# A change to a kernel

A Trainium2 kernel in Tile for eight cores. Each change is traced through the code before it is run; then its result is given, and at the end why.

## The inputs

From the reference program:

~~~python
D_MODEL = 1024
BATCH = 1
SEQ = 512
DEPTH = 1
MEM_LEN = 256
N_BRANCH = 3
MIX_W = D_MODEL // 2
CONV_K = 3
SB_HEADS = 8
SB_HEAD_DIM = MIX_W // SB_HEADS
SB_BLOCK = 128
RET_HEADS = 4
RET_HEAD_DIM = MIX_W // RET_HEADS
RET_CHUNK = 128
XA_HEADS = 4
XA_HEAD_DIM = D_MODEL // XA_HEADS
D_FF = 4 * D_MODEL
ROPE_BASE = 10000.0
EPS = 1e-6
SPLIT_POINTS = tuple(MIX_W * i for i in range(1, 11))
IN_COLS = 10 * MIX_W + N_BRANCH * D_MODEL
kernel_name = "hybrid_gated_conv_stickbreak_retention_block"
_drawn_inputs = setup_float32
def setup_float32(seed: int = 0) -> dict:
    key = jax.random.key(0)
    ks = jax.random.split(key, 20)
    f32 = jnp.float32
    def nrm(k, shape, scale):
        return jax.random.normal(k, shape, f32) * scale
    return {
        "x": nrm(ks[0], (BATCH, SEQ, D_MODEL), 1.0),
        "mem": nrm(ks[1], (BATCH, MEM_LEN, D_MODEL), 1.0),
        "norm_mix_g": 1.0 + nrm(ks[2], (DEPTH, D_MODEL), 0.02),
        "w_in": nrm(ks[3], (DEPTH, D_MODEL, IN_COLS), D_MODEL ** -0.5),
        "b_gate": nrm(ks[4], (DEPTH, N_BRANCH, D_MODEL), 0.02),
        "conv_w": nrm(ks[5], (DEPTH, CONV_K, MIX_W), CONV_K ** -0.5),
        "conv_b": nrm(ks[6], (DEPTH, MIX_W), 0.02),
        "ret_norm_g": 1.0 + nrm(ks[7], (DEPTH, MIX_W), 0.02),
        "w_branch": nrm(ks[8], (DEPTH, N_BRANCH, MIX_W, D_MODEL), MIX_W ** -0.5),
        "w_o": nrm(ks[9], (DEPTH, D_MODEL, D_MODEL), D_MODEL ** -0.5),
        "norm_xa_g": 1.0 + nrm(ks[10], (DEPTH, D_MODEL), 0.02),
        "norm_mem_g": 1.0 + nrm(ks[11], (DEPTH, D_MODEL), 0.02),
        "w_xq": nrm(ks[12], (DEPTH, D_MODEL, D_MODEL), D_MODEL ** -0.5),
        "w_xkv": nrm(ks[13], (DEPTH, D_MODEL, 2 * D_MODEL), D_MODEL ** -0.5),
        "w_xo": nrm(ks[14], (DEPTH, D_MODEL, D_MODEL), D_MODEL ** -0.5),
        "norm_mlp_g": 1.0 + nrm(ks[15], (DEPTH, D_MODEL), 0.02),
        "w_up": nrm(ks[16], (DEPTH, D_MODEL, D_FF), D_MODEL ** -0.5),
        "w_down": nrm(ks[17], (DEPTH, D_FF, D_MODEL), D_FF ** -0.5),
        "final_g": 1.0 + nrm(ks[18], (D_MODEL,), 0.02),
    }
def setup_float32(seed=0):
    import zlib
    import numpy as np
    out = dict(_drawn_inputs(seed))
    spreads = {}
    factors = {'b_gate': 8.0,
     'conv_b': 5.815,
     'ret_norm_g': 8.0,
     'norm_xa_g': 8.0,
     'norm_mem_g': 8.0,
     'norm_mlp_g': 9.959,
     'final_g': 8.51}
    for name, (base, spread) in spreads.items():
        noise = np.random.default_rng([zlib.crc32(name.encode()), seed]).standard_normal(out[name].shape)
        drawn = base * np.exp(spread * noise) if base else spread * noise
        out[name] = __import__('jax').numpy.asarray(drawn.astype(out[name].dtype))
    for name, factor in factors.items():
        out[name] = (out[name] * factor).astype(out[name].dtype)
    return out
def setup_inputs():
    return {k: jnp.asarray(v).astype(jnp.bfloat16) for k, v in setup_float32(0).items()}
~~~

## The kernel

This version passes the check below.

~~~python
import math
import numpy as np
import ml_dtypes
import concourse.bass as bass
from concourse import mybir
BF = mybir.dt.bfloat16
FH = mybir.dt.float16
F32 = mybir.dt.float32
AF = mybir.ActivationFunctionType
ALU = mybir.AluOpType
AX = mybir.AxisListType
G8 = [list(range(8))]
EPS = 1e-6
bf16 = ml_dtypes.bfloat16
def input_shard_spec():
    c = ("core_a", "core_b", "hbm")
    return {"w_up": (None, None, c), "w_down": (None, c, None)}
def _consts():
    ident = np.eye(128)
    rot = np.zeros((128, 128))
    for d in range(64):
        rot[d + 64, d] = -1.0
        rot[d, d + 64] = 1.0
    sel = np.zeros((128, 64))
    for d in range(64):
        sel[64 + d, d] = 1.0
    r = np.arange(128)
    negl = np.where(r[:, None] >= r[None, :], -1.0, 0.0)
    neg1 = -np.ones((128, 128))
    one = np.ones((128, 128))
    strict = np.where(r[:, None] < r[None, :], 1.0, 0.0)
    negbig = np.where(r[:, None] < r[None, :], 0.0, -1e30)
    cols = np.concatenate([ident, rot, sel, negl, neg1, one, strict, negbig], axis=1)
    pos = np.arange(512, dtype=np.float64)
    inv = 10000.0 ** (-np.arange(0, 128, 2, dtype=np.float64) / 128)
    ang = pos[:, None] * inv[None, :]
    cos = np.concatenate([np.cos(ang).T, np.cos(ang).T], 0)
    sin = np.concatenate([np.sin(ang).T, np.sin(ang).T], 0)
    rel = np.arange(512)[None, :] - r[:, None]
    dec = []
    for h in range(4):
        lg = math.log1p(-(2.0 ** (-5.0 - h)))
        dec.append(np.where(rel >= 0, np.exp(np.maximum(rel, 0) * lg), 0.0) * 128 ** -0.5)
    return cols.astype(bf16), np.concatenate([cos, sin], 1).astype(np.float16), np.stack(dec).astype(np.float32)
def kernel(tc, ins, outs):
    nc = tc.nc
    out = outs[0]
    mm = nc.tensor.matmul
    pid = nc.sync.partition_id()
    hd = nc.sync.snap(pid // 2)
    cols_np, tabs_np, dec_np = _consts()
    cdram = nc.inline_tensor(cols_np, name="ctab")
    tdram = nc.inline_tensor(tabs_np, name="rtab")
    ddram = nc.inline_tensor(dec_np, name="dtab")
    sbuf = tc.sbuf_pool(name="sb", bufs=1)
    psum = tc.psum_pool(name="ps", bufs=8)
    wkp = tc.sbuf_pool(name="wk", bufs=2)
    with sbuf as sb, psum as pp, wkp as wk:
        def PS(dt=F32, shape=None):
            if dt == F32:
                return pp.tile(shape or [128, 512], F32, tag="ps", name="ps")
            return pp.tile(shape or [128, 1024], dt, tag="ps", name="psb")
        share = dict(xt="t8a", mt="t8a", h3a="t8a", xxn="t8b", mxn="t8b", rd="t8b", hT="t8c", pd="t8c", wg="t8d", ya="t8d",
                     wb01="w16a", wmlp="w16a", wo="w16b", wxo="w16b", mT="t4a", uu="t4a")
        def T(name, shape, dt=FH):
            return sb.tile(shape, dt, name=name, tag=share.get(name, name))
        dma = nc.sync.dma_start
        xt = T("xt", [128, 4, 1024], BF)
        xr = ins["x"][0].rearrange("(i p) d -> p i d", p=128)
        for i in range(4):
            dma(out=xt[:, i, :], in_=xr[:, i, :])
        ct = T("ct", [128, cols_np.shape[1]], BF)
        dma(out=ct[:], in_=cdram[:, :])
        o = 0
        cdict = {}
        for nme, w in [("ident", 128), ("rot", 128), ("sel", 64), ("negl", 128), ("neg1", 128), ("one", 128), ("strict", 128), ("negbig", 128)]:
            cdict[nme] = ct[:, o:o + w]
            o += w
        ident, rot, sel, negl, neg1, one, strict, negbig = [cdict[k] for k in ("ident", "rot", "sel", "negl", "neg1", "one", "strict", "negbig")]
        vrow = T("vrow", [48, 128], BF)
        nc.vector.memset(vrow[:], 0.0)
        vd = nc.sync.dma_start
        for n, nm in enumerate(["norm_mix_g", "norm_mem_g", "norm_xa_g", "norm_mlp_g"]):
            vd(out=vrow[8 * n:8 * n + 8, :], in_=ins[nm].rearrange("o (k p) -> (o k) p", p=128))
        vd(out=vrow[32:40, :], in_=ins["final_g"].rearrange("(k p) -> k p", p=128))
        vd(out=vrow[40:43, :], in_=ins["b_gate"][0].rearrange("n (t p) -> (n t) p", p=128)[bass.ds(pid * 3, 3), :])
        vd(out=vrow[43:44, :], in_=ins["ret_norm_g"].rearrange("o (h p) -> (o h) p", p=128)[bass.ds(hd, 1), :])
        vd(out=vrow[44:47, 0:64], in_=ins["conv_w"][0][:, bass.ds(pid * 64, 64)])
        vd(out=vrow[47:48, 0:64], in_=ins["conv_b"][:, bass.ds(pid * 64, 64)])
        wr = ins["w_in"][0].rearrange("(k p) f -> p k f", p=128)
        wg = T("wg", [128, 8, 384], BF)
        dma(out=wg[:], in_=wr[:, :, bass.ds(pid * 384 + 5120, 384)])
        wrq = T("wrq", [128, 8, 128], BF)
        wrk = T("wrk", [128, 8, 128], BF)
        wrg = T("wrg", [128, 8, 128], BF)
        wv = T("wv", [128, 8, 192], BF)
        wsqk = T("wsqk", [128, 8, 128], BF)
        wcch = T("wcch", [128, 8, 128], BF)
        wcb = T("wcb", [128, 8, 64], BF)
        dma(out=wrg[:], in_=wr[:, :, bass.ds(hd * 128 + 512 * 9, 128)])
        dma(out=wsqk[:, :, 0:64], in_=wr[:, :, bass.ds(pid * 64 + 512 * 3, 64)])
        dma(out=wsqk[:, :, 64:128], in_=wr[:, :, bass.ds(pid * 64 + 512 * 4, 64)])
        dma(out=wv[:, :, 0:64], in_=wr[:, :, bass.ds(pid * 64 + 512 * 5, 64)])
        dma(out=wv[:, :, 64:192], in_=wr[:, :, bass.ds(hd * 128 + 512 * 8, 128)])
        dma(out=wrq[:], in_=wr[:, :, bass.ds(hd * 128 + 512 * 6, 128)])
        dma(out=wrk[:], in_=wr[:, :, bass.ds(hd * 128 + 512 * 7, 128)])
        tab = T("tab", [128, 2, 512])
        dma(out=tab[:].rearrange("p a b -> p (a b)"), in_=tdram[:, :])
        dec = T("dec", [128, 512], F32)
        dma(out=dec[:], in_=ddram[bass.ds(hd, 1), :, :].rearrange("o p f -> (o p) f"))
        dma(out=wcch[:, :, 0:64], in_=wr[:, :, bass.ds(pid * 64 + 512, 64)])
        dma(out=wcch[:, :, 64:128], in_=wr[:, :, bass.ds(pid * 64 + 1024, 64)])
        dma(out=wcb[:], in_=wr[:, :, bass.ds(pid * 64, 64)])
        mt = T("mt", [128, 2, 1024], BF)
        dma(out=mt[:], in_=ins["mem"][0].rearrange("(i p) d -> p i d", p=128))
        wkv = T("wkv", [128, 8, 2, 128], BF)
        kvr = ins["w_xkv"][0].rearrange("(k p) f -> p k f", p=128)
        dma(out=wkv[:, :, 0, :], in_=kvr[:, :, bass.ds(pid * 128, 128)])
        dma(out=wkv[:, :, 1, :], in_=kvr[:, :, bass.ds(pid * 128 + 1024, 128)])
        xo = T("xo", [64, 1024], BF)
        dma(out=xo[:], in_=ins["x"][0][bass.ds(pid * 64, 64), :])
        wb01 = T("wb01", [128, 8, 1024], BF)
        wbr = ins["w_branch"][0]
        dma(out=wb01[0:64, :, :], in_=wbr[0].rearrange("(r p) d -> p r d", p=64))
        dma(out=wb01[64:128, :, :], in_=wbr[1].rearrange("(r p) d -> p r d", p=64))
        wb2 = T("wb2", [128, 4, 1024], BF)
        dma(out=wb2[:], in_=wbr[2].rearrange("(r p) d -> p r d", p=128))
        wo = T("wo", [128, 8, 1024], BF)
        wxq = T("wxq", [128, 8, 1024], BF)
        for w, nm in [(wo, "w_o"), (wxq, "w_xq")]:
            dma(out=w[:], in_=ins[nm][0].rearrange("(k p) d -> p k d", p=128))
        junk = T("junk", [128, 512], BF)
        nc.vector.memset(junk[:], 0.0)
        jps = PS()
        for _ in range(14):
            mm(jps[:], lhsT=junk[:, 0:128], rhs=junk[:], start=True, stop=True)
        idh = T("idh", [128, 128])
        nc.vector.tensor_copy(idh[:], ident)
        nhalf = T("nhalf", [128, 8], F32)
        nc.vector.memset(nhalf[:], -0.5)
        vps = PS(BF)
        nc.tensor.transpose(vps[:, 0:48], vrow[:], ident[0:48, 0:48])
        vec = T("vec", [128, 48], F32)
        nc.vector.tensor_copy(vec[:], vps[:, 0:48])
        g_mix, g_mem, g_xa, g_mlp, g_fin = [vec[:, 8 * n:8 * n + 8] for n in range(5)]
        qsc = T("qsc", [128, 1], F32)
        nc.vector.memset(qsc[0:64, :], 0.125)
        nc.vector.memset(qsc[64:128, :], 1.0)
        epst = T("epst", [128, 1], F32)
        nc.vector.memset(epst[:], EPS)
        def norm_rows(src, nt, g, dst, name):
            ss = T(name + "ss", [128, nt], F32)
            rs = T(name + "rs", [128, nt], F32)
            xn = T(name + "xn", [128, nt, 1024])
            for i in range(nt):
                jk = wk.tile([128, 1024], BF, name="sqj")
                if i % 2 == 0:
                    nc.scalar.activation(jk[:], src[:, i, :], AF.Square, accum_out=ss[:, i:i + 1])
                else:
                    nc.vector.scalar_tensor_tensor(jk[:], src[:, i, :], 1.0, src[:, i, :], ALU.mult, ALU.mult, accum_out=ss[:, i:i + 1])
                nc.vector.tensor_scalar(rs[:, i:i + 1], ss[:, i:i + 1], 1.0 / 1024, EPS, ALU.mult, ALU.add)
                nc.gpsimd.tensor_tensor(rs[:, i:i + 1], rs[:, i:i + 1], nhalf[:, 0:1], ALU.pow)
                nc.vector.tensor_scalar(xn[:, i, :], src[:, i, :], rs[:, i:i + 1], None, ALU.mult)
            for k2 in range(4):
                tp = PS(FH)
                for kk in range(2):
                    k = 2 * k2 + kk
                    for i in range(nt):
                        c0 = kk * 512 + i * 128
                        nc.tensor.transpose(tp[:, c0:c0 + 128], xn[:, i, 128 * k:128 * k + 128], idh[:])
                for kk in range(2):
                    k = 2 * k2 + kk
                    s = tp[:, kk * 512:kk * 512 + nt * 128]
                    if kk == 0:
                        nc.scalar.activation(dst[:, k, :], s, AF.Copy, scale=g[:, k:k + 1])
                    else:
                        nc.vector.tensor_scalar(dst[:, k, :], s, g[:, k:k + 1], None, ALU.mult)
        hT = T("hT", [128, 8, 512])
        norm_rows(xt, 4, g_mix, hT, "x")
        gs = T("gs", [128, 8, 3, 64])
        gps = [PS() for _ in range(3)]
        for k in range(8):
            for t in range(3):
                mm(gps[t][:], lhsT=wg[:, k, 128 * t:128 * t + 128], rhs=hT[:, k, :], start=k == 0, stop=k == 7)
        for t in range(3):
            nc.scalar.activation(gs[:, :, t, :], gps[t][:].rearrange("p (s r) -> p s r", s=8), AF.Sigmoid, bias=vec[:, 40 + t:41 + t])
        gall = T("gall", [128, 8, 192])
        with tc.collective(replica_groups=G8, shared_outs=[gall[:]], sems=1, stream="a") as cc:
            n = cc.remote_dma_broadcast_einops(gall[:], gs[:].rearrange("p s t r -> p s (t r)"), remote_sem=cc.sems[0], rearrange="R p S f -> S p R f")
            cc.wait_inc(cc.sems[0], n, acquire=[gall[:]])
        def proj(w, m=128, o_=None):
            ps = o_ if o_ is not None else PS()[0:m, :]
            for k in range(8):
                mm(ps, lhsT=w[:, k, :], rhs=hT[:, k, :], start=k == 0, stop=k == 7)
            return ps
        rgp = proj(wrg)
        sig = T("sig", [128, 512])
        nc.scalar.activation(sig[:], rgp, AF.Sigmoid)
        sg = T("sg", [128, 512])
        nc.vector.scalar_tensor_tensor(sg[:], rgp, vec[:, 43:44], sig[:], ALU.mult, ALU.mult)
        nc.scalar.preload_act_table_set("natural_log_exp_and_others")
        qkp = proj(wsqk)
        qk = T("qk", [128, 512])
        nc.scalar.activation(qk[:], qkp, AF.Copy, scale=qsc[:])
        vsb = T("vsb", [128, 4, 64])
        vrt = T("vrt", [128, 4, 128])
        vmean = T("vmean", [128, 4], F32)
        for i in range(4):
            vp = PS()
            for k in range(8):
                mm(vp[:, 0:192], lhsT=hT[:, k, 128 * i:128 * i + 128], rhs=wv[:, k, :], start=k == 0, stop=k == 7)
            nc.vector.reduce_sum(vmean[:, i:i + 1], vp[:, 64:192], axis=AX.X)
            nc.vector.tensor_scalar(vmean[:, i:i + 1], vmean[:, i:i + 1], 1.0 / 128, None, ALU.mult)
            nc.vector.tensor_scalar(vrt[:, i, :], vp[:, 64:192], vmean[:, i:i + 1], None, ALU.subtract)
            nc.scalar.activation(vsb[:, i, :], vp[:, 0:64], AF.Copy)
        kps = PS()
        mm(kps[0:64, :], lhsT=sel, rhs=qk[:], start=True, stop=True)
        kT = T("kT", [64, 512])
        nc.vector.tensor_copy(kT[:], kps[0:64, :])
        br = T("br", [128, 8, 2, 64])
        zps, sps = [], []
        for i in range(4):
            W = 512 - 128 * i
            z = PS()
            mm(z[:, 0:W], lhsT=kT[:, 128 * i:128 * i + 128], rhs=qk[0:64, 128 * i:512], start=True, stop=False, skip_group_check=True)
            t_ = wk.tile([128, 512], F32, name="sbt")
            nc.scalar.activation(t_[:, 0:W], z[:, 0:W], AF.Abs)
            nc.scalar.activation(t_[:, 0:W], t_[:, 0:W], AF.Exp, scale=-1.0)
            nc.scalar.activation(t_[:, 0:W], t_[:, 0:W], AF.Ln, bias=1.0)
            s_ = T(f"sp{i}", [128, W])
            nc.vector.scalar_tensor_tensor(s_[:], z[:, 0:W], 0.0, t_[:, 0:W], ALU.max, ALU.add)
            nc.vector.tensor_tensor(s_[:, 0:128], s_[:, 0:128], strict, ALU.mult)
            zps.append(z)
            sps.append(s_)
        osb = PS()
        for i in reversed(range(4)):
            W = 512 - 128 * i
            z = zps[i]
            mm(z[:, 0:128], lhsT=ident, rhs=negbig, start=False, stop=False, skip_group_check=True)
            for j in range(i + 1, 4):
                mm(z[:, 128 * (j - i):W], lhsT=neg1, rhs=sps[j][:], start=False, stop=False, skip_group_check=True)
            mm(z[:, 0:W], lhsT=negl, rhs=sps[i][:], start=False, stop=True, skip_group_check=True)
        a_s = []
        for i in range(4):
            W = 512 - 128 * i
            a_ = T(f"a{i}", [128, W])
            nc.scalar.activation(a_[:], zps[i][:, 0:W], AF.Exp)
            a_s.append(a_)
        for i in range(4):
            mm(osb[64:128, 128 * i:512], lhsT=vsb[:, i, :], rhs=a_s[i][:], start=i == 0, stop=i == 3, skip_group_check=True)
        nc.vector.tensor_copy(br[64:128, :, 0, :], osb[64:128, :].rearrange("p (s r) -> p s r", s=8))
        qr = []
        for n, w in enumerate([wrq, wrk]):
            p_ = proj(w)
            b_ = wk.tile([128, 512], FH, name="rb")
            nc.scalar.activation(b_[:], p_, AF.Copy)
            rp = PS()
            mm(rp[:], lhsT=rot, rhs=b_[:], start=True, stop=True)
            t1 = wk.tile([128, 512], FH, name="rt1")
            nc.vector.tensor_tensor(t1[:], rp[:], tab[:, 1, :], ALU.mult)
            t2 = wk.tile([128, 512], FH, name="rt2")
            nc.vector.tensor_tensor(t2[:], b_[:], tab[:, 0, :], ALU.mult)
            q_ = T(f"qr{n}", [128, 512])
            nc.vector.tensor_tensor(q_[:], t1[:], t2[:], ALU.add)
            qr.append(q_)
        oret = PS()
        for j in range(4):
            W = 512 - 128 * j
            s_ = PS()
            mm(s_[:, 0:W], lhsT=qr[1][:, 128 * j:128 * j + 128], rhs=qr[0][:, 128 * j:512], start=True, stop=True)
            sm = wk.tile([128, 512], FH, name="sm")
            nc.vector.tensor_tensor(sm[:, 0:W], s_[:, 0:W], dec[:, 0:W], ALU.mult)
            mm(oret[:, 128 * j:512], lhsT=vrt[:, j, :], rhs=sm[:, 0:W], start=j == 0, stop=j == 3, skip_group_check=True)
        osq = T("osq", [128, 512], BF)
        nc.scalar.activation(osq[:], oret[:], AF.Square)
        varp = PS()
        mm(varp[:], lhsT=one, rhs=osq[:], start=True, stop=True)
        rsd = T("rsd", [128, 512], F32)
        nc.scalar.activation(rsd[:], varp[:], AF.Ln, scale=1.0 / 128, bias=epst[:])
        nc.scalar.activation(rsd[:], rsd[:], AF.Exp, scale=-0.5)
        nc.vector.tensor_tensor(rsd[:], rsd[:], sg[:], ALU.mult)
        nc.vector.tensor_tensor(br[:, :, 1, :], oret[:].rearrange("p (s r) -> p s r", s=8), rsd[:].rearrange("p (s r) -> p s r", s=8), ALU.mult)
        ccp = proj(wcch)
        cch = T("cch", [128, 512])
        nc.scalar.activation(cch[:], ccp, AF.Copy)
        cbp = proj(wcb, 64)
        chp = PS()
        mm(chp[0:64, :], lhsT=sel, rhs=cch[:], start=True, stop=True)
        u = T("u", [64, 514])
        nc.vector.memset(u[:, 0:2], 0.0)
        nc.vector.tensor_tensor(u[:, 2:514], chp[0:64, :], cch[0:64, :], ALU.mult)
        cv = T("cv", [64, 512], F32)
        nc.vector.tensor_scalar(cv[:], u[:, 0:512], vec[0:64, 44:45], vec[0:64, 47:48], ALU.mult, ALU.add)
        nc.vector.scalar_tensor_tensor(cv[:], u[:, 1:513], vec[0:64, 45:46], cv[:], ALU.mult, ALU.add)
        nc.vector.scalar_tensor_tensor(cv[:], u[:, 2:514], vec[0:64, 46:47], cv[:], ALU.mult, ALU.add)
        nc.vector.tensor_tensor(br[0:64, :, 0, :], cbp.rearrange("p (s r) -> p s r", s=8), cv[:].rearrange("p (s r) -> p s r", s=8), ALU.mult)
        ball = T("ball", [128, 8, 128])
        with tc.collective(replica_groups=G8, shared_outs=[ball[:]], sems=1, stream="b") as cc:
            n = cc.remote_dma_broadcast_einops(ball[:], br[:].rearrange("p s a r -> p s (a r)"), remote_sem=cc.sems[0], rearrange="R p S f -> S p R f")
            cc.wait_inc(cc.sems[0], n, acquire=[ball[:]])
        mT = T("mT", [128, 8, 256])
        norm_rows(mt, 2, g_mem, mT, "m")
        kvm = T("kvm", [128, 512])
        kp = PS()
        for k in range(8):
            mm(kp[:, 0:256], lhsT=wkv[:, k, 0, :], rhs=mT[:, k, :], start=k == 0, stop=k == 7)
        vp2 = PS()
        for i in range(2):
            for k in range(8):
                mm(vp2[:, 128 * i:128 * i + 128], lhsT=mT[:, k, 128 * i:128 * i + 128], rhs=wkv[:, k, 1, :], start=k == 0, stop=k == 7)
        nc.scalar.activation(kvm[:, 0:256], kp[:, 0:256], AF.Copy)
        nc.vector.tensor_copy(kvm[:, 256:512], vp2[:, 0:256])
        kv = T("kv", [128, 8, 512])
        with tc.collective(replica_groups=G8, shared_outs=[kv[:]], sems=1, stream="c") as cc:
            n = cc.remote_dma_broadcast_einops(kv[:], kvm[:], remote_sem=cc.sems[0], repeat="R p f -> S p R f")
            cc.wait_inc(cc.sems[0], n, acquire=[kv[:]])
        xoT = T("xoT", [128, 8, 64], BF)
        xp = PS(BF)
        for k in range(8):
            nc.tensor.transpose(xp[:, 64 * k:64 * k + 64], xo[:, 128 * k:128 * k + 128], ident[0:64, 0:64])
        nc.vector.tensor_copy(xoT[:].rearrange("p k r -> p (k r)"), xp[:, 0:512])
        ga = gall[:].rearrange("p r (t f) -> p (r t) f", t=3)
        up = [PS() for _ in range(3)]
        for j in range(8):
            js, jc = slice(64 * j, 64 * j + 64), slice(128 * j, 128 * j + 128)
            for r in range(8):
                mm(up[0][:, js], lhsT=wb01[0:64, r, jc], rhs=ball[0:64, r, 0:64], start=r == 0, stop=r == 7)
                mm(up[1][:, js], lhsT=wb01[64:128, r, jc], rhs=ball[64:128, r, 0:64], start=r == 0, stop=r == 7)
            for h in range(4):
                mm(up[2][:, js], lhsT=wb2[:, h, jc], rhs=ball[:, 2 * h, 64:128], start=h == 0, stop=h == 3)
        mg = T("mg", [128, 8, 64])
        tm = [T(f"tm{n}", [128, 8, 64]) for n in range(3)]
        for hf in range(2):
            hs = slice(4 * hf, 4 * hf + 4)
            for n in range(3):
                nc.vector.tensor_tensor(tm[n][:, hs, :], up[n][:].rearrange("p (j r) -> p j r", j=8)[:, hs, :], ga[:, 8 * n + 4 * hf:8 * n + 4 * hf + 4, :], ALU.mult)
            nc.vector.tensor_tensor(tm[0][:, hs, :], tm[0][:, hs, :], tm[1][:, hs, :], ALU.add)
            nc.vector.tensor_tensor(mg[:, hs, :], tm[0][:, hs, :], tm[2][:, hs, :], ALU.add)
        def lin(w, src):
            ps = PS()
            for j in range(8):
                for k in range(8):
                    mm(ps[:, 64 * j:64 * j + 64], lhsT=w[:, k, 128 * j:128 * j + 128], rhs=src[:, k, :], start=k == 0, stop=k == 7)
            return ps[:].rearrange("p (j r) -> p j r", j=8)
        def norm_cols(xin, g, dst, name):
            sq = wk.tile([128, 8, 64], BF, name="nsq")
            nc.scalar.activation(sq[:], xin[:], AF.Square)
            xg = wk.tile([128, 8, 64], F32, name="nxg")
            nc.vector.tensor_tensor(xg[:], xin[:], g.unsqueeze(2).to_broadcast([128, 8, 64]), ALU.mult)
            sp = PS()
            for k in range(8):
                mm(sp[:, 0:64], lhsT=one, rhs=sq[:, k, :], start=k == 0, stop=k == 7)
            rs = wk.tile([128, 64], F32, name="nrs")
            nc.scalar.activation(rs[:], sp[:, 0:64], AF.Ln, scale=1.0 / 1024, bias=epst[:])
            nc.scalar.activation(rs[:], rs[:], AF.Exp, scale=-0.5)
            nc.vector.tensor_tensor(dst[:], xg[:], rs[:].unsqueeze(1).to_broadcast([128, 8, 64]), ALU.mult)
        y = lin(wo, mg)
        wxo = T("wxo", [128, 8, 1024], BF)
        dma(out=wxo[:], in_=ins["w_xo"][0].rearrange("(k p) d -> p k d", p=128))
        wmlp = T("wmlp", [128, 8192], BF)
        wup = wmlp[:, 0:4096].rearrange("p (k d) -> p k d", k=8)
        wdn = wmlp[:, 4096:8192].rearrange("p (k d) -> p k d", k=4)
        dma(out=wup, in_=ins["w_up"][0].rearrange("(k p) d -> p k d", p=128))
        dma(out=wdn, in_=ins["w_down"][0].rearrange("(k p) d -> p k d", p=128))
        x1 = T("x1", [128, 8, 64], F32)
        nc.vector.tensor_tensor(x1[:], y, xoT[:], ALU.add)
        h2 = T("h2", [128, 8, 64])
        norm_cols(x1, g_xa, h2, "n1")
        qp = lin(wxq, h2)
        qx = T("qx", [128, 8, 64])
        nc.scalar.activation(qx[:], qp, AF.Copy)
        sc = PS()
        for hl in range(2):
            for dk in range(2):
                for hh in range(2):
                    h = 2 * hh + hl
                    mm(sc[64 * hh:64 * hh + 64, 256 * hl:256 * hl + 256], lhsT=qx[:, 2 * h + dk, :], rhs=kv[:, 2 * h + dk, 0:256], start=dk == 0, stop=dk == 1)
        mx = T("mx", [128, 2], F32)
        nc.vector.reduce_max(mx[:], sc[:].rearrange("p (a m) -> p a m", a=2), axis=AX.X)
        nmx = T("nmx", [128, 2], F32)
        nc.vector.tensor_scalar(nmx[:], mx[:], -1.0 / 16, None, ALU.mult)
        pe_ = T("pe", [128, 2, 256])
        sm2 = T("sm2", [128, 2], F32)
        for hl in range(2):
            nc.scalar.activation(pe_[:, hl, :], sc[:, 256 * hl:256 * hl + 256], AF.Exp, scale=1.0 / 16, bias=nmx[:, hl:hl + 1], accum_out=sm2[:, hl:hl + 1])
        rc = T("rc", [128, 2], F32)
        nc.vector.reciprocal(rc[:], sm2[:])
        for hl in range(2):
            nc.vector.tensor_scalar(pe_[:, hl, :], pe_[:, hl, :], rc[:, hl:hl + 1], None, ALU.mult)
        ptp = PS(FH)
        for b in range(4):
            nc.tensor.transpose(ptp[:, 128 * b:128 * b + 128], pe_[:].rearrange("p a m -> p (a m)")[:, 128 * b:128 * b + 128], idh[:])
        pT = T("pT", [128, 4, 128])
        nc.vector.tensor_copy(pT[:].rearrange("p a b -> p (a b)"), ptp[:, 0:512])
        op = PS()
        for h in range(4):
            hh, hl = h // 2, h % 2
            for dk in range(2):
                j = 2 * h + dk
                for m in range(2):
                    mm(op[:, 64 * j:64 * j + 64], lhsT=kv[:, j, 256 + 128 * m:384 + 128 * m], rhs=pT[:, 2 * hl + m, 64 * hh:64 * hh + 64], start=m == 0, stop=m == 1)
        ox = T("ox", [128, 8, 64])
        nc.scalar.activation(ox[:], op[:].rearrange("p (j r) -> p j r", j=8), AF.Copy)
        y2 = lin(wxo, ox)
        x2 = T("x2", [128, 8, 64], F32)
        nc.vector.tensor_tensor(x2[:], y2, x1[:], ALU.add)
        h3 = T("h3", [128, 8, 64])
        norm_cols(x2, g_mlp, h3, "n2")
        h3a = T("h3a", [128, 8, 512])
        with tc.collective(replica_groups=G8, shared_outs=[h3a[:]], sems=1, stream="d") as cc:
            n = cc.remote_dma_broadcast_einops(h3a[:], h3[:].rearrange("p k r -> p (k r)"), remote_sem=cc.sems[0], repeat="R p f -> S p R f")
            cc.wait_inc(cc.sems[0], n, acquire=[h3a[:]])
        h3v = h3a[:].rearrange("p r (k c) -> p r k c", k=8)
        uu = T("uu", [128, 4, 512], BF)
        for f in range(4):
            p_ = PS()
            for k in range(8):
                mm(p_[:], lhsT=wup[:, k, 128 * f:128 * f + 128], rhs=h3v[:, :, k, :], start=k == 0, stop=k == 7)
            rl = wk.tile([128, 512], F32, name="rl")
            nc.scalar.activation(rl[:], p_[:], AF.Relu)
            nc.vector.tensor_tensor(uu[:, f, :], rl[:], rl[:], ALU.mult)
        pd = T("pd", [128, 8, 8, 64], BF)
        for j in range(8):
            p_ = PS()
            for f in range(4):
                mm(p_[:], lhsT=wdn[:, f, 128 * j:128 * j + 128], rhs=uu[:, f, :], start=f == 0, stop=f == 3)
            pv = p_[:].rearrange("p (s r) -> p s r", s=8)
            if j % 2 == 0:
                nc.scalar.activation(pd[:, :, j, :], pv, AF.Copy)
            else:
                nc.vector.tensor_copy(pd[:, :, j, :], pv)
        rd = T("rd", [128, 8, 512], BF)
        with tc.collective(replica_groups=G8, shared_outs=[rd[:]], sems=1, stream="e") as cc:
            n = cc.remote_dma_broadcast_einops(rd[:], pd[:].rearrange("p s j r -> p s (j r)"), remote_sem=cc.sems[0], rearrange="R p S f -> S p R f")
            cc.wait_inc(cc.sems[0], n, acquire=[rd[:]])
        sp = PS()
        for r in range(8):
            mm(sp[:], lhsT=ident, rhs=rd[:, r, :], start=r == 0, stop=r == 7)
        x3 = T("x3", [128, 8, 64], F32)
        nc.vector.tensor_tensor(x3[:], sp[:].rearrange("p (j r) -> p j r", j=8), x2[:], ALU.add)
        yo = T("yo", [128, 8, 64], BF)
        norm_cols(x3, g_fin, yo, "n3")
        tp = PS(BF)
        for j in range(8):
            jh, jl = j // 4, j % 4
            nc.tensor.transpose(tp[64 * jh:64 * jh + 64, 128 * jl:128 * jl + 128], yo[:, j, :], ident)
        yr = T("yr", [128, 512], BF)
        nc.vector.tensor_copy(yr[:], tp[:, 0:512])
        ya = T("ya", [128, 8, 512], BF)
        with tc.collective(replica_groups=G8, shared_outs=[ya[:]], sems=1, stream="f") as cc:
            n = cc.remote_dma_broadcast_einops(ya[:], yr[:], remote_sem=cc.sems[0], repeat="R p f -> S p R f")
            cc.wait_inc(cc.sems[0], n, acquire=[ya[:]])
        for jh in range(2):
            dma(out=out[0].rearrange("(r p) d -> p r d", p=64)[:, :, 512 * jh:512 * jh + 512], in_=ya[64 * jh:64 * jh + 64, :, :])
~~~

## The check

Each version is built for the chip and then run in the instruction-level simulator with its race detector on. The run must end, and the outputs must be finite and agree with the reference within bounds. A version can fail by a data race, a semaphore race, a deadlock, NaN or inf, wrong values, a read of memory that it has not written, or a refusal by the build. The simulator fills memory that was never written with NaN and refuses most reads of bytes that still belong to an earlier tile. Tile gives a tile its slot at its first write; tiles of one tag take their slots in the order in which the code first writes them, while other ready work may be reordered; a deadlock over slots is found when the kernel is built.

## Change 1, to the kernel above

~~~diff
--- before.py
+++ after.py
@@ -48,6 +48,9 @@
     mm = nc.tensor.matmul
     pid = nc.sync.partition_id()
     hd = nc.sync.snap(pid // 2)
+    gpid = nc.gpsimd.partition_id()
+    ghd = nc.gpsimd.snap(gpid // 2)
+    nc.scalar.preload_act_table_set("natural_log_exp_and_others")
     cols_np, tabs_np, dec_np = _consts()
     cdram = nc.inline_tensor(cols_np, name="ctab")
     tdram = nc.inline_tensor(tabs_np, name="rtab")
@@ -60,17 +63,19 @@
             if dt == F32:
                 return pp.tile(shape or [128, 512], F32, tag="ps", name="ps")
             return pp.tile(shape or [128, 1024], dt, tag="ps", name="psb")
-        share = dict(xt="t8a", mt="t8a", h3a="t8a", xxn="t8b", mxn="t8b", rd="t8b", hT="t8c", pd="t8c", wg="t8d", ya="t8d",
-                     wb01="w16a", wmlp="w16a", wo="w16b", wxo="w16b", mT="t4a", uu="t4a")
+        share = dict(ya="wg", wb01="w16a", wxo="w16a", wo="w16b", wmlp="w16b", uu="mT", mt="mxt", h3a0="xt0", h3a1="xt1",
+                     x1="wrq", x2="wrk", x3="wrg", tm0="sp0", tm1="a0", tm2="sig")
+        share.update({f"pd{q}": f"xxn{q}" for q in range(4)})
+        share.update({f"rd{q}": f"hT{q}" for q in range(4)})
         def T(name, shape, dt=FH):
             return sb.tile(shape, dt, name=name, tag=share.get(name, name))
         dma = nc.sync.dma_start
-        xt = T("xt", [128, 4, 1024], BF)
+        xts = [T(f"xt{q}", [128, 2, 1024], BF) for q in range(2)]
         xr = ins["x"][0].rearrange("(i p) d -> p i d", p=128)
         for i in range(4):
-            dma(out=xt[:, i, :], in_=xr[:, i, :])
+            dma(out=xts[i // 2][:, i % 2, :], in_=xr[:, i, :])
         ct = T("ct", [128, cols_np.shape[1]], BF)
-        dma(out=ct[:], in_=cdram[:, :])
+        nc.scalar.dma_start(out=ct[:], in_=cdram[:, :])
         o = 0
         cdict = {}
         for nme, w in [("ident", 128), ("rot", 128), ("sel", 64), ("negl", 128), ("neg1", 128), ("one", 128), ("strict", 128), ("negbig", 128)]:
@@ -78,15 +83,15 @@
             o += w
         ident, rot, sel, negl, neg1, one, strict, negbig = [cdict[k] for k in ("ident", "rot", "sel", "negl", "neg1", "one", "strict", "negbig")]
         vrow = T("vrow", [48, 128], BF)
-        nc.vector.memset(vrow[:], 0.0)
-        vd = nc.sync.dma_start
+        nc.gpsimd.memset(vrow[:], 0.0)
+        vd = nc.gpsimd.dma_start
         for n, nm in enumerate(["norm_mix_g", "norm_mem_g", "norm_xa_g", "norm_mlp_g"]):
             vd(out=vrow[8 * n:8 * n + 8, :], in_=ins[nm].rearrange("o (k p) -> (o k) p", p=128))
         vd(out=vrow[32:40, :], in_=ins["final_g"].rearrange("(k p) -> k p", p=128))
-        vd(out=vrow[40:43, :], in_=ins["b_gate"][0].rearrange("n (t p) -> (n t) p", p=128)[bass.ds(pid * 3, 3), :])
-        vd(out=vrow[43:44, :], in_=ins["ret_norm_g"].rearrange("o (h p) -> (o h) p", p=128)[bass.ds(hd, 1), :])
-        vd(out=vrow[44:47, 0:64], in_=ins["conv_w"][0][:, bass.ds(pid * 64, 64)])
-        vd(out=vrow[47:48, 0:64], in_=ins["conv_b"][:, bass.ds(pid * 64, 64)])
+        vd(out=vrow[40:43, :], in_=ins["b_gate"][0].rearrange("n (t p) -> (n t) p", p=128)[bass.ds(gpid * 3, 3), :])
+        vd(out=vrow[43:44, :], in_=ins["ret_norm_g"].rearrange("o (h p) -> (o h) p", p=128)[bass.ds(ghd, 1), :])
+        vd(out=vrow[44:47, 0:64], in_=ins["conv_w"][0][:, bass.ds(gpid * 64, 64)])
+        vd(out=vrow[47:48, 0:64], in_=ins["conv_b"][:, bass.ds(gpid * 64, 64)])
         wr = ins["w_in"][0].rearrange("(k p) f -> p k f", p=128)
         wg = T("wg", [128, 8, 384], BF)
         dma(out=wg[:], in_=wr[:, :, bass.ds(pid * 384 + 5120, 384)])
@@ -136,13 +141,13 @@
             mm(jps[:], lhsT=junk[:, 0:128], rhs=junk[:], start=True, stop=True)
         idh = T("idh", [128, 128])
         nc.vector.tensor_copy(idh[:], ident)
-        nhalf = T("nhalf", [128, 8], F32)
-        nc.vector.memset(nhalf[:], -0.5)
         vps = PS(BF)
         nc.tensor.transpose(vps[:, 0:48], vrow[:], ident[0:48, 0:48])
         vec = T("vec", [128, 48], F32)
         nc.vector.tensor_copy(vec[:], vps[:, 0:48])
         g_mix, g_mem, g_xa, g_mlp, g_fin = [vec[:, 8 * n:8 * n + 8] for n in range(5)]
+        nb = T("nb", [128, 3], F32)
+        nc.vector.tensor_scalar(nb[:], vps[:, 40:43], -1.0, None, ALU.mult)
         qsc = T("qsc", [128, 1], F32)
         nc.vector.memset(qsc[0:64, :], 0.125)
         nc.vector.memset(qsc[64:128, :], 1.0)
@@ -151,39 +156,44 @@
         def norm_rows(src, nt, g, dst, name):
             ss = T(name + "ss", [128, nt], F32)
             rs = T(name + "rs", [128, nt], F32)
-            xn = T(name + "xn", [128, nt, 1024])
+            xns = [T(f"{name}xn{i}", [128, 1024]) for i in range(nt)]
             for i in range(nt):
-                jk = wk.tile([128, 1024], BF, name="sqj")
-                if i % 2 == 0:
-                    nc.scalar.activation(jk[:], src[:, i, :], AF.Square, accum_out=ss[:, i:i + 1])
-                else:
-                    nc.vector.scalar_tensor_tensor(jk[:], src[:, i, :], 1.0, src[:, i, :], ALU.mult, ALU.mult, accum_out=ss[:, i:i + 1])
-                nc.vector.tensor_scalar(rs[:, i:i + 1], ss[:, i:i + 1], 1.0 / 1024, EPS, ALU.mult, ALU.add)
-                nc.gpsimd.tensor_tensor(rs[:, i:i + 1], rs[:, i:i + 1], nhalf[:, 0:1], ALU.pow)
-                nc.vector.tensor_scalar(xn[:, i, :], src[:, i, :], rs[:, i:i + 1], None, ALU.mult)
+                jk = wk.tile([128, 512], BF, name="sqj")
+                jk2 = wk.tile([128, 512], BF, name="sqj2", bufs=1)
+                nc.scalar.activation(jk[:], src[i][:, 0:512], AF.Square, accum_out=ss[:, i:i + 1])
+                nc.vector.scalar_tensor_tensor(jk2[:], src[i][:, 512:1024], 1.0, src[i][:, 512:1024], ALU.mult, ALU.mult, accum_out=rs[:, i:i + 1])
+                nc.vector.tensor_tensor(rs[:, i:i + 1], rs[:, i:i + 1], ss[:, i:i + 1], ALU.add)
+                nc.scalar.activation(rs[:, i:i + 1], rs[:, i:i + 1], AF.Ln, scale=1.0 / 1024, bias=epst[:])
+                nc.scalar.activation(rs[:, i:i + 1], rs[:, i:i + 1], AF.Exp, scale=-0.5)
+                nc.vector.tensor_scalar(xns[i][:], src[i][:, :], rs[:, i:i + 1], None, ALU.mult)
             for k2 in range(4):
                 tp = PS(FH)
                 for kk in range(2):
                     k = 2 * k2 + kk
                     for i in range(nt):
                         c0 = kk * 512 + i * 128
-                        nc.tensor.transpose(tp[:, c0:c0 + 128], xn[:, i, 128 * k:128 * k + 128], idh[:])
+                        nc.tensor.transpose(tp[:, c0:c0 + 128], xns[i][:, 128 * k:128 * k + 128], idh[:])
                 for kk in range(2):
                     k = 2 * k2 + kk
                     s = tp[:, kk * 512:kk * 512 + nt * 128]
                     if kk == 0:
-                        nc.scalar.activation(dst[:, k, :], s, AF.Copy, scale=g[:, k:k + 1])
+                        nc.scalar.activation(dst[k], s, AF.Copy, scale=g[:, k:k + 1])
                     else:
-                        nc.vector.tensor_scalar(dst[:, k, :], s, g[:, k:k + 1], None, ALU.mult)
-        hT = T("hT", [128, 8, 512])
-        norm_rows(xt, 4, g_mix, hT, "x")
+                        nc.vector.tensor_scalar(dst[k], s, g[:, k:k + 1], None, ALU.mult)
+        hTs = [T(f"hT{q}", [128, 2, 512]) for q in range(4)]
+        hT = [hTs[k // 2][:, k % 2, :] for k in range(8)]
+        norm_rows([xts[i // 2][:, i % 2, :] for i in range(4)], 4, g_mix, hT, "x")
         gs = T("gs", [128, 8, 3, 64])
         gps = [PS() for _ in range(3)]
         for k in range(8):
             for t in range(3):
-                mm(gps[t][:], lhsT=wg[:, k, 128 * t:128 * t + 128], rhs=hT[:, k, :], start=k == 0, stop=k == 7)
+                mm(gps[t][:], lhsT=wg[:, k, 128 * t:128 * t + 128], rhs=hT[k], start=k == 0, stop=k == 7)
         for t in range(3):
-            nc.scalar.activation(gs[:, :, t, :], gps[t][:].rearrange("p (s r) -> p s r", s=8), AF.Sigmoid, bias=vec[:, 40 + t:41 + t])
+            ge = wk.tile([128, 512], F32, name="ge")
+            nc.scalar.activation(ge[:], gps[t][:], AF.Exp, scale=-1.0, bias=nb[:, t:t + 1])
+            nc.vector.tensor_scalar(ge[:], ge[:], 1.0, None, ALU.add)
+            with nc.allow_low_precision("fp16 gates"):
+                nc.vector.reciprocal(gs[:, :, t, :], ge[:].rearrange("p (s r) -> p s r", s=8))
         gall = T("gall", [128, 8, 192])
         with tc.collective(replica_groups=G8, shared_outs=[gall[:]], sems=1, stream="a") as cc:
             n = cc.remote_dma_broadcast_einops(gall[:], gs[:].rearrange("p s t r -> p s (t r)"), remote_sem=cc.sems[0], rearrange="R p S f -> S p R f")
@@ -191,14 +201,15 @@
         def proj(w, m=128, o_=None):
             ps = o_ if o_ is not None else PS()[0:m, :]
             for k in range(8):
-                mm(ps, lhsT=w[:, k, :], rhs=hT[:, k, :], start=k == 0, stop=k == 7)
+                mm(ps, lhsT=w[:, k, :], rhs=hT[k], start=k == 0, stop=k == 7)
             return ps
         rgp = proj(wrg)
-        sig = T("sig", [128, 512])
-        nc.scalar.activation(sig[:], rgp, AF.Sigmoid)
+        sig = T("sig", [128, 512], F32)
+        nc.scalar.activation(sig[:], rgp, AF.Exp, scale=-1.0)
+        nc.vector.tensor_scalar(sig[:], sig[:], 1.0, None, ALU.add)
+        nc.vector.reciprocal(sig[:], sig[:])
         sg = T("sg", [128, 512])
         nc.vector.scalar_tensor_tensor(sg[:], rgp, vec[:, 43:44], sig[:], ALU.mult, ALU.mult)
-        nc.scalar.preload_act_table_set("natural_log_exp_and_others")
         qkp = proj(wsqk)
         qk = T("qk", [128, 512])
         nc.scalar.activation(qk[:], qkp, AF.Copy, scale=qsc[:])
@@ -208,7 +219,7 @@
         for i in range(4):
             vp = PS()
             for k in range(8):
-                mm(vp[:, 0:192], lhsT=hT[:, k, 128 * i:128 * i + 128], rhs=wv[:, k, :], start=k == 0, stop=k == 7)
+                mm(vp[:, 0:192], lhsT=hT[k][:, 128 * i:128 * i + 128], rhs=wv[:, k, :], start=k == 0, stop=k == 7)
             nc.vector.reduce_sum(vmean[:, i:i + 1], vp[:, 64:192], axis=AX.X)
             nc.vector.tensor_scalar(vmean[:, i:i + 1], vmean[:, i:i + 1], 1.0 / 128, None, ALU.mult)
             nc.vector.tensor_scalar(vrt[:, i, :], vp[:, 64:192], vmean[:, i:i + 1], None, ALU.subtract)
@@ -299,7 +310,7 @@
             n = cc.remote_dma_broadcast_einops(ball[:], br[:].rearrange("p s a r -> p s (a r)"), remote_sem=cc.sems[0], rearrange="R p S f -> S p R f")
             cc.wait_inc(cc.sems[0], n, acquire=[ball[:]])
         mT = T("mT", [128, 8, 256])
-        norm_rows(mt, 2, g_mem, mT, "m")
+        norm_rows([mt[:, i, :] for i in range(2)], 2, g_mem, [mT[:, k, :] for k in range(8)], "m")
         kvm = T("kvm", [128, 512])
         kp = PS()
         for k in range(8):
@@ -406,36 +417,46 @@
         nc.vector.tensor_tensor(x2[:], y2, x1[:], ALU.add)
         h3 = T("h3", [128, 8, 64])
         norm_cols(x2, g_mlp, h3, "n2")
-        h3a = T("h3a", [128, 8, 512])
-        with tc.collective(replica_groups=G8, shared_outs=[h3a[:]], sems=1, stream="d") as cc:
-            n = cc.remote_dma_broadcast_einops(h3a[:], h3[:].rearrange("p k r -> p (k r)"), remote_sem=cc.sems[0], repeat="R p f -> S p R f")
-            cc.wait_inc(cc.sems[0], n, acquire=[h3a[:]])
-        h3v = h3a[:].rearrange("p r (k c) -> p r k c", k=8)
+        h3a = [T(f"h3a{q}", [128, 8, 256]) for q in range(2)]
+        with tc.collective(replica_groups=G8, shared_outs=[a_[:] for a_ in h3a], sems=2, stream="d") as cc:
+            for q in range(2):
+                n = cc.remote_dma_broadcast_einops(h3a[q][:], h3[:, 4 * q:4 * q + 4, :].rearrange("p k r -> p (k r)"), remote_sem=cc.sems[q], repeat="R p f -> S p R f")
+            for q in range(2):
+                cc.wait_inc(cc.sems[q], n, acquire=[h3a[q][:]])
+        h3v = [a_[:].rearrange("p r (k c) -> p r k c", k=4) for a_ in h3a]
         uu = T("uu", [128, 4, 512], BF)
+        ups = [PS() for _ in range(4)]
+        for q in range(2):
+            for f in range(4):
+                for k in range(4 * q, 4 * q + 4):
+                    mm(ups[f][:], lhsT=wup[:, k, 128 * f:128 * f + 128], rhs=h3v[q][:, :, k - 4 * q, :], start=k == 0, stop=k == 7)
         for f in range(4):
-            p_ = PS()
-            for k in range(8):
-                mm(p_[:], lhsT=wup[:, k, 128 * f:128 * f + 128], rhs=h3v[:, :, k, :], start=k == 0, stop=k == 7)
+            p_ = ups[f]
             rl = wk.tile([128, 512], F32, name="rl")
             nc.scalar.activation(rl[:], p_[:], AF.Relu)
             nc.vector.tensor_tensor(uu[:, f, :], rl[:], rl[:], ALU.mult)
-        pd = T("pd", [128, 8, 8, 64], BF)
-        for j in range(8):
-            p_ = PS()
-            for f in range(4):
-                mm(p_[:], lhsT=wdn[:, f, 128 * j:128 * j + 128], rhs=uu[:, f, :], start=f == 0, stop=f == 3)
-            pv = p_[:].rearrange("p (s r) -> p s r", s=8)
-            if j % 2 == 0:
-                nc.scalar.activation(pd[:, :, j, :], pv, AF.Copy)
-            else:
-                nc.vector.tensor_copy(pd[:, :, j, :], pv)
-        rd = T("rd", [128, 8, 512], BF)
-        with tc.collective(replica_groups=G8, shared_outs=[rd[:]], sems=1, stream="e") as cc:
-            n = cc.remote_dma_broadcast_einops(rd[:], pd[:].rearrange("p s j r -> p s (j r)"), remote_sem=cc.sems[0], rearrange="R p S f -> S p R f")
-            cc.wait_inc(cc.sems[0], n, acquire=[rd[:]])
+        NP = 4
+        pd = [T(f"pd{q}", [128, 8, 128], BF) for q in range(NP)]
+        rd = [T(f"rd{q}", [128, 8, 128], BF) for q in range(NP)]
         sp = PS()
-        for r in range(8):
-            mm(sp[:], lhsT=ident, rhs=rd[:, r, :], start=r == 0, stop=r == 7)
+        with tc.collective(replica_groups=G8, shared_outs=[r_[:] for r_ in rd], sems=NP, stream="e") as cc:
+            for q in range(NP):
+                for jj in range(2):
+                    j = 2 * q + jj
+                    p_ = PS()
+                    for f in range(4):
+                        mm(p_[:], lhsT=wdn[:, f, 128 * j:128 * j + 128], rhs=uu[:, f, :], start=f == 0, stop=f == 3)
+                    pv = p_[:].rearrange("p (s r) -> p s r", s=8)
+                    if j % 2 == 0:
+                        nc.scalar.activation(pd[q][:, :, 64 * jj:64 * jj + 64], pv, AF.Copy)
+                    else:
+                        nc.vector.tensor_copy(pd[q][:, :, 64 * jj:64 * jj + 64], pv)
+                n = cc.remote_dma_broadcast_einops(rd[q][:], pd[q][:], remote_sem=cc.sems[q], rearrange="R p S f -> S p R f")
+            for q in range(NP):
+                cc.wait_inc(cc.sems[q], n, acquire=[rd[q][:]])
+        for q in range(NP):
+            for r in range(8):
+                mm(sp[:, 128 * q:128 * q + 128], lhsT=ident, rhs=rd[q][:, r, :], start=r == 0, stop=r == 7)
         x3 = T("x3", [128, 8, 64], F32)
         nc.vector.tensor_tensor(x3[:], sp[:].rearrange("p (j r) -> p j r", j=8), x2[:], ALU.add)
         yo = T("yo", [128, 8, 64], BF)
~~~

### Trace

1. Hunks, in order.
 - Head: `gpid`, `ghd` on gpsimd; the table preload moves to the start.
 - `share` is rewritten; `xt` becomes `xt0`, `xt1`; `ct` loads from the scalar queue; the `vrow` memset and loads move to gpsimd.
 - `nhalf` is dropped; `nb` is read from `vps`.
 - `norm_rows`: half rows on two engines, Ln/Exp for the root, tiles `xxn0..3`, and `dst` as a list.
 - `hT` becomes four tiles; the gates and `sig` become exp, add, reciprocal.
 - `h3a`: two tiles, two semaphores. `ups`: four banks.
 - `pd`, `rd`: four tiles each, four semaphores, with the down matmuls inside the collective.

2. Do the new tags hold what they must? `xt0` is 2·1024·2 = 4096 B and `h3a0` is 8·256·2 = 4096. `xxn0` is 2048 and `pd0` 8·128·2 = 2048. `hT0` is 2·512·2 = 2048 and `rd0` 2048. `wrq` and `x1` are 2048 each; `sp0` and `tm0` 1024 each; `sig` is now 2048 against 1024 for `tm2`. `wg` is 6144, and its slot grows to 8192 for `ya`. The name built by `f"{name}xn{i}"` with name "x" is `xxn0`, which matches the `pd0` entry.

3. Does the total fit? In bytes per partition:
 - xt 8192, ct 1920, vrow 256, wg 8192, wrq/wrk/wrg 6144, wv 3072, wsqk+wcch+wcb 5120: 32896.
 - tab 2048, dec 2048, mxt 4096, wkv 4096, xo 2048: 47232.
 - w16a, w16b, wxq 49152, wb2 8192: 104576.
 - junk, idh, vec 1472 and seven small tiles at 32 each, 224: 106272.
 - xxn 8192, hT 8192, gs 3072, gall 3072, sig 2048, sg 1024, qk 1024: 132896.
 - vsb, vrt, vmean, kT 2592, br 2048, sp 2560, a 2560, qr 2048, osq 1024, rsd 2048: 147776.
 - cch, u (padded to 1056), cv 4128, ball 2048, mxn 4096, mT 4096, kvm 1024, kv 8192: 171360.
 - xoT, mg, h2, qx, pe, pT, ox, h3, yo, yr 10240 and four small tiles 128: 181728.
 - wk: sbt 4096, rb/rt1/rt2/sm 8192, nsq 2048, nxg 4096, nrs 512, rl 4096, ge 4096, sqj 2048, sqj2 1024: 30208.
 Total 211936. The Trainium skill's SBUF page gives 224 − 16 = about 208 KiB usable, 212992 B. The sum fits with 1056 B to spare; builder constants not printed would have to fit in that.

4. Can a reused slot be waited on for ever? `wxo` takes `wb01`'s slot: `wb01` is last read in the `up` loop, before `y = lin(wo, mg)`. `wmlp` takes `wo`'s slot: `wo` is last read by that `lin`, and `dma(out=wup` follows it. The sync queue then carries wxo, wup, wdn, each waiting on matmuls that need none of them. `x1` follows the last read of `wrq` in the retention loop; `tm0`, `tm1`, `tm2` follow the stick-breaking matmuls and `sg`. `uu` follows the kv matmuls on `mT`. Every predecessor's last reader precedes the successor and does not depend on it.

5. Is `vrow` complete before the transpose? The gpsimd memset covers 48 rows, then loads overwrite 0:40, 40:43, 43:44, 44:47 and 47:48. Only rows 44:48 keep zero columns 64:128. The loads write over the memset and the transpose reads all of it; Tile tracks those accesses and adds the waits. Each engine uses its own register: `gpid` and `ghd` appear only in `vd` calls, which are gpsimd.

6. `norm_rows`, i = 0: ScalarE writes `ss[:,0]` from columns 0:512, VectorE writes `rs[:,0]` from 512:1024, then `rs += ss`, `Ln(rs/1024 + eps)` and `Exp(-0.5·)`. That is the inverse root as before. `epst` is memset before the first call. At i = 3 the source is `xts[1][:, 1, :]`, loaded as row block 3. For `mt`, i = 1 is `mt[:, 1, :]`. `jk2` has one slot and no reader; its reuse is a write after a write on one engine. The removed `pow` was the only reader of `nhalf`, so nothing reads a missing name.

7. Does every reader of `hT` use the list? `gps`, `proj` and the `vp` loop take `hT[k]`, with k = 7 at `hTs[3][:, 1, :]`. The printed remainder has no `hT[:, k`.

8. Gates: `nb` = −vec[40:43], one PSUM input, legal on VectorE. ACTIVATE computes func(scale·in + bias), so `ge` = exp(−z − b); plus one and reciprocal gives the sigmoid. With normalised rows and `w_in` scaled by D^-0.5, z is a few units, so exp stays finite. The fp16 output is inside `allow_low_precision`. The three `gps[t]` banks are read in full and `gs[:, :, t, :]` is filled for t = 0, 1, 2. `sig` in fp32 likewise.

9. Activation tables: Exp, Ln, Abs, Copy, Square and Relu were already used after the same preload; Sigmoid is gone. A function outside the set would get a compiler-placed load in any case.

10. Stream d. q = 0 sends `h3[:, 0:4, :]`, 256 columns, into `h3a0[p, R, 256]` on `sems[0]`; q = 1 sends 4:8 into `h3a1` on `sems[1]`. The transfers have equal shape, so the last `n` serves both waits. Could an increment of one satisfy the other's wait? The semaphores are separate, and each wait acquires its own tile. `h3v[q][:, :, k - 4*q, :]` is [128, 8, 64]; k = 4 gives index 0 of q = 1, k = 7 index 3.

11. `ups`: four interleaved accumulation groups. The PSUM page says a `first_mm` clears bits over its own bank; each `ups[f]` is a 2 KiB bank, so group f = 1 leaves f = 0 alone, and q = 1 continues with start false. Four of eight slots are held.

12. Stream e, q = 0: j = 0 by ScalarE into columns 0:64, j = 1 by VectorE into 64:128, both before the broadcast of `pd[0]`. q = 3 covers j = 6, 7. Do the PSUM slots jam? `sp` is created before the loop, but its first write follows all eight `p_`; each `p_` is freed by its copy, needing no remote data. All four sends precede the four waits, so no core waits before sending.

13. Final sum: `rd[q][:, r, :]` holds (jj, r) for j = 2q + jj, placed at `sp[:, 128q:128q+128]`, which is j·64 as the later view expects. Each new `start` clears bits in the bank, not data. Does an unfinished group lose its sum? Groups run q by q, eight matmuls each on TensorE in code order, all of one q ready after one wait; group 0 is complete when group 1 starts.

14. Weighing. No certain fault was found. The riskiest new accesses are the peers' writes into reused slots, `rd[q]` over `hT{q}` and `h3a` over `xt`; `shared_outs=[r_[:] for r_ in rd]` declares the former, and `cc.wait_inc(cc.sems[q], n, acquire=[rd[q][:]])` closes the reads. The thin 1056 B margin and the compute inside the collective, whose builder rules the Trainium skill does not state, are the residual risks. A pass is forecast.

Verdict before the run: it passes the check (chance of passing: 79 in 100).

### Result

The version passed the check.

## Why change 1 passed

A near version was refused by the build:

~~~text
ValueError: Not enough space for pool "wk" with 30.5 kb per partition, max_allocated=0 in MemoryType.SB. There was 5.375 kb per partition left
Pool allocated at kernel.py:68
~~~

From that version to this one (the hunks that bear on the fault; 3 others are left out):

~~~diff
--- before.py
+++ after.py
@@ -64,13 +64,15 @@
                 return pp.tile(shape or [128, 512], F32, tag="ps", name="ps")
             return pp.tile(shape or [128, 1024], dt, tag="ps", name="psb")
-        share = dict(xt="t8a", mt="t8a", xxn="t8b", mxn="t8b", **{f"rd{q}": f"rdt{q}" for q in range(0)}, hT="t8c", wg="t8d", ya="t8d",
-                     wb01="w16a", wmlp="w16a", wo="w16b", wxo="w16b", mT="t4a", uu="t4a")
+        share = dict(ya="wg", wb01="w16a", wxo="w16a", wo="w16b", wmlp="w16b", uu="mT", mt="mxt", h3a0="xt0", h3a1="xt1",
+                     x1="wrq", x2="wrk", x3="wrg", tm0="sp0", tm1="a0", tm2="sig")
+        share.update({f"pd{q}": f"xxn{q}" for q in range(4)})
+        share.update({f"rd{q}": f"hT{q}" for q in range(4)})
         def T(name, shape, dt=FH):
             return sb.tile(shape, dt, name=name, tag=share.get(name, name))
         dma = nc.sync.dma_start
-        xt = T("xt", [128, 4, 1024], BF)
+        xts = [T(f"xt{q}", [128, 2, 1024], BF) for q in range(2)]
         xr = ins["x"][0].rearrange("(i p) d -> p i d", p=128)
         for i in range(4):
-            dma(out=xt[:, i, :], in_=xr[:, i, :])
+            dma(out=xts[i // 2][:, i % 2, :], in_=xr[:, i, :])
         ct = T("ct", [128, cols_np.shape[1]], BF)
         nc.scalar.dma_start(out=ct[:], in_=cdram[:, :])
@@ -155,14 +157,14 @@
             ss = T(name + "ss", [128, nt], F32)
             rs = T(name + "rs", [128, nt], F32)
-            xn = T(name + "xn", [128, nt, 1024])
+            xns = [T(f"{name}xn{i}", [128, 1024]) for i in range(nt)]
             for i in range(nt):
                 jk = wk.tile([128, 512], BF, name="sqj")
-                jk2 = wk.tile([128, 512], BF, name="sqj2")
-                nc.scalar.activation(jk[:], src[:, i, 0:512], AF.Square, accum_out=ss[:, i:i + 1])
-                nc.vector.scalar_tensor_tensor(jk2[:], src[:, i, 512:1024], 1.0, src[:, i, 512:1024], ALU.mult, ALU.mult, accum_out=rs[:, i:i + 1])
+                jk2 = wk.tile([128, 512], BF, name="sqj2", bufs=1)
+                nc.scalar.activation(jk[:], src[i][:, 0:512], AF.Square, accum_out=ss[:, i:i + 1])
+                nc.vector.scalar_tensor_tensor(jk2[:], src[i][:, 512:1024], 1.0, src[i][:, 512:1024], ALU.mult, ALU.mult, accum_out=rs[:, i:i + 1])
                 nc.vector.tensor_tensor(rs[:, i:i + 1], rs[:, i:i + 1], ss[:, i:i + 1], ALU.add)
                 nc.scalar.activation(rs[:, i:i + 1], rs[:, i:i + 1], AF.Ln, scale=1.0 / 1024, bias=epst[:])
                 nc.scalar.activation(rs[:, i:i + 1], rs[:, i:i + 1], AF.Exp, scale=-0.5)
-                nc.vector.tensor_scalar(xn[:, i, :], src[:, i, :], rs[:, i:i + 1], None, ALU.mult)
+                nc.vector.tensor_scalar(xns[i][:], src[i][:, :], rs[:, i:i + 1], None, ALU.mult)
             for k2 in range(4):
                 tp = PS(FH)
@@ -171,19 +173,20 @@
                     for i in range(nt):
                         c0 = kk * 512 + i * 128
-                        nc.tensor.transpose(tp[:, c0:c0 + 128], xn[:, i, 128 * k:128 * k + 128], idh[:])
+                        nc.tensor.transpose(tp[:, c0:c0 + 128], xns[i][:, 128 * k:128 * k + 128], idh[:])
                 for kk in range(2):
                     k = 2 * k2 + kk
                     s = tp[:, kk * 512:kk * 512 + nt * 128]
                     if kk == 0:
-                        nc.scalar.activation(dst[:, k, :], s, AF.Copy, scale=g[:, k:k + 1])
+                        nc.scalar.activation(dst[k], s, AF.Copy, scale=g[:, k:k + 1])
                     else:
-                        nc.vector.tensor_scalar(dst[:, k, :], s, g[:, k:k + 1], None, ALU.mult)
-        hT = T("hT", [128, 8, 512])
-        norm_rows(xt, 4, g_mix, hT, "x")
+                        nc.vector.tensor_scalar(dst[k], s, g[:, k:k + 1], None, ALU.mult)
+        hTs = [T(f"hT{q}", [128, 2, 512]) for q in range(4)]
+        hT = [hTs[k // 2][:, k % 2, :] for k in range(8)]
+        norm_rows([xts[i // 2][:, i % 2, :] for i in range(4)], 4, g_mix, hT, "x")
         gs = T("gs", [128, 8, 3, 64])
         gps = [PS() for _ in range(3)]
         for k in range(8):
             for t in range(3):
-                mm(gps[t][:], lhsT=wg[:, k, 128 * t:128 * t + 128], rhs=hT[:, k, :], start=k == 0, stop=k == 7)
+                mm(gps[t][:], lhsT=wg[:, k, 128 * t:128 * t + 128], rhs=hT[k], start=k == 0, stop=k == 7)
         for t in range(3):
             ge = wk.tile([128, 512], F32, name="ge")
~~~

SBUF space is where this version could most easily have broken. The change creates `h3a0/1`, `pd0..3` and `rd0..3` as separate tiles, 8192 B per partition for each group. In the near version none of these names has an entry in `share`, so each takes new space, as do `x1`, `x2`, `x3` (6144 B) and `tm0..2` (3072 B). That is 33792 B. Its old pairs, `mt` with `xt` and `mxn` with `xxn`, save 8192 B that this version spends. The net saving of the new map is 25600 B.

The message leaves 5.375 kb (5504 B) for a `wk` of 30.5 kb (31232 B). Adding 25600 gives 31104 B, still 128 B short of that pool. The line `jk2 = wk.tile([128, 512], BF, name="sqj2", bufs=1)` takes 1024 B off `wk`, giving 30208 B, which fits with 896 B left.

So both the `share` entries and `bufs=1` are needed. Splitting `xn` and `hT` into quarter tiles supplies the slots that `pd{q}` and `rd{q}` reuse. The deciding rule, that the pool must fit in what remains of the partition, comes from the message; the byte counts come from the code.

On a chip. No chip run of this version is shown, and a pass in the simulator leaves that open.

The trace in hindsight. The forecast was right. Step 3 decided it: its sums of 181728 B for `sb` and 30208 B for `wk` recount correctly. Its "1056 B to spare" is false: it rests on the page's approximate 208 KiB, while the near version's remainder implies 896 B (212832 − 211936). Step 14 repeats it as "The thin 1056 B margin"; again 896 B. The trace named `sqj2` at 1024 B but did not see that a second buffer would have broken the build. The pass settles both doubts of step 14: the margin suffices, and the builder accepts the compute inside the collective. Step 12's conclusion holds, but it does not need all four sends to precede the four waits: a `cc.wait_inc` without a blocking option only declares the count and by itself holds no engine, so here it could not delay a send into another `rd` tile; later reads and writes of `rd[q]` wait.

To carry over. When a change splits tiles and adds new names, add up pool bytes including each work tag's buffer count, and check that each new name either fits in the space left or has a `share` entry whose slot is free by then; treat a page's "about" limit as inexact to some hundred bytes.
